# A change to a kernel

A Trainium2 kernel in raw Bass for eight cores. Each change is traced through the code before it is run; then its result is given, and at the end why.

## The inputs

From the reference program:

~~~python
D_MODEL = 1024
BATCH = 8
SEQ = 4096
DEPTH = 1
DA_HEADS = 4
DA_V_DIM = D_MODEL // (2 * DA_HEADS)
DA_HEAD_DIM = DA_V_DIM // 2
A_QK = DA_HEADS * 2 * DA_HEAD_DIM
A_V = DA_HEADS * DA_V_DIM
Q_BLOCK = 128
GLA_HEADS = 4
GLA_DV = D_MODEL // (2 * GLA_HEADS)
GLA_DK = GLA_DV // 2
B_QK = GLA_HEADS * GLA_DK
B_V = GLA_HEADS * GLA_DV
GLA_GATE_RANK = 16
GLA_TAU = 16.0
GLA_CHUNK = 64
RMS_EPS = 1e-6
SPLITS = (A_QK, A_QK, A_V, A_V,
          B_QK, B_QK, B_V, B_V, GLA_GATE_RANK,
          D_MODEL, D_MODEL)
D_IN = sum(SPLITS)
kernel_name = 'hybrid_diffattn_gla_gated_merge'
def setup_inputs(seed: int = 0) -> dict:
    key = jax.random.key(seed)
    ks = jax.random.split(key, 16)
    L = DEPTH
    nrm = jax.random.normal
    f32 = jnp.float32
    return {
        'x': nrm(ks[0], (BATCH, SEQ, D_MODEL), f32),
        'g_pre': 1.0 + 0.05 * nrm(ks[1], (L, D_MODEL), f32),
        'w_in': nrm(ks[2], (L, D_MODEL, D_IN), f32) * D_MODEL ** -0.5,
        'lam_q1': 0.1 * nrm(ks[3], (L, DA_HEAD_DIM), f32),
        'lam_k1': 0.1 * nrm(ks[4], (L, DA_HEAD_DIM), f32),
        'lam_q2': 0.1 * nrm(ks[5], (L, DA_HEAD_DIM), f32),
        'lam_k2': 0.1 * nrm(ks[6], (L, DA_HEAD_DIM), f32),
        'g_sub_a': 1.0 + 0.05 * nrm(ks[7], (L, DA_V_DIM), f32),
        'w_alpha': nrm(ks[8], (L, GLA_GATE_RANK, B_QK), f32) * GLA_GATE_RANK ** -0.5,
        'b_alpha': 0.1 * nrm(ks[9], (L, B_QK), f32),
        'g_sub_b': 1.0 + 0.05 * nrm(ks[10], (L, GLA_DV), f32),
        'w_up_a': nrm(ks[11], (L, A_V, D_MODEL), f32) * A_V ** -0.5,
        'w_up_b': nrm(ks[12], (L, B_V, D_MODEL), f32) * B_V ** -0.5,
        'w_out': nrm(ks[13], (L, D_MODEL, D_MODEL), f32) * D_MODEL ** -0.5,
        'g_post': 1.0 + 0.05 * nrm(ks[14], (L, D_MODEL), f32),
    }
~~~

## The kernel

This version passes the check below. Parts that the changes do not touch are left out, as marked.

~~~python
import math
from contextlib import ExitStack
import numpy as np
import ml_dtypes
import concourse.bass as bass
import concourse.mybir as mybir
from concourse.bass_utils import run_bass_kernel_spmd
F32 = mybir.dt.float32
BF16 = mybir.dt.bfloat16
I32 = mybir.dt.int32
AF = mybir.ActivationFunctionType
ALU = mybir.AluOpType
AX = mybir.AxisListType
S = 4096
D = 1024
T = 512
NT = S // T
DIN = 5648
EPS = 1e-6
LAM_INIT = 0.8 - 0.6 * math.exp(-0.3 * 0)
SLOPES = [2.0 ** (-8.0 * (h + 1) / 4) for h in range(4)]
C_QA, C_KA, C_VA, C_ZA, C_QB, C_VB, C_ZB, C_LR, C_GA, C_GB = 0, 512, 1024, 1536, 2048, 2560, 3072, 3584, 3600, 4624
W_QA, W_KA, W_VA, W_ZA, W_QK, W_VB, W_ZB, W_G, W_U, W_O = 0, 1, 2, 3, 4, 5, 6, 7, 11, 13
PLAIN_COL = {W_QA: C_QA, W_KA: C_KA, W_VA: C_VA, W_ZA: C_ZA, W_QK: C_QB, W_VB: C_VB, W_ZB: C_ZB}
NCHUNK = 15
EXP_SHIFT = 20.0
NORM_Q, NORM_K = 2.5, 160.0
UNDERFLOW = 104.0
REACH = [min(S, math.ceil((2.0 * math.sqrt(NORM_Q * NORM_K) + UNDERFLOW) / s / 128.0 + 127.0 / 128.0) - 1) for s in SLOPES]
ENGS = ("pe", "act", "dve", "pool", "sp")
SEM_LAT = 0.15
class _Buf:
    __slots__ = ("pool", "seq", "i", "users", "left", "before")
    def __init__(self, pool, seq):
        self.pool = pool
        self.seq = seq
        self.i = None
        self.users = []
        self.left = 0
        self.before = ()
# ... lines 41 to 43 left out
class _Prog:
    def __init__(self):
        self.ops = []
        self.last_writer = {}
        self.readers = {}
        self.stream = None
        self.work = {}
        self.early = {}
        self.pools, self.fifo, self.made, self.given, self.base, self.limit = {}, {}, {}, {}, {}, {}
    def pool(self, name, n, fifo=True, early=0):
        self.pools[name] = [None] * (n + early)
        self.base[name] = n
        self.limit[name] = None
        self.fifo[name] = fifo
        self.made[name] = 0
        self.given[name] = 0
    def close(self, name):
        self.limit[name] = self.made[name]
    def at(self, *stream):
        self.stream = stream
    def buf(self, pool):
        self.made[pool] += 1
        return _Buf(pool, self.made[pool] - 1)
    def op(self, alts, fn, reads=(), writes=(), dma=None, nbytes=0, mode=None, atom=None, claim=(), after=(), table=None):
        o = _Op()
        o.alts, o.fn, o.eng = alts, fn, None
        o.is_dma, o.nbytes = dma is not None, nbytes
        o.sem, o.val, o.needs_inc = dma, 0, o.is_dma
        o.idx, o.mode, o.atom, o.table = len(self.ops), mode, atom, table
        o.stream = self.stream
        o.prio = self.work.get(o.stream, 0.0)
        if "pe" in alts:
            self.work[o.stream] = o.prio + alts["pe"][0]
        o.succ, o.start, o.fin, o.ready = [], 0.0, 0.0, 0.0
        deps = {}
        for k in reads:
            w = self.last_writer.get(k)
            if w is not None:
                deps[w.idx] = (w, 0)
        for k in writes:
            for r in self.readers.get(k, ()):
                deps.setdefault(r.idx, (r, 1))
            w = self.last_writer.get(k)
            if w is not None and deps.get(w.idx, (w, 9))[1] != 0:
                deps[w.idx] = (w, 2)
        deps.pop(o.idx, None)
        o.deps = list(deps.values())
        pre = {}
        for k in after:
            for r in self.readers.get(k, ()):
                pre[r.idx] = r
            w = self.last_writer.get(k)
            if w is not None:
                pre[w.idx] = w
        o.pre = [r for i, r in pre.items() if i not in deps]
        o.bufs = []
        if self.early:
            for k in list(reads) + list(writes):
                b = k[0] if isinstance(k, tuple) else k
                if isinstance(b, _Buf) and b.pool in self.early:
                    self.readers.setdefault(self.early[b.pool], []).append(o)
        for k in list(reads) + list(writes) + list(claim):
            b = k[0] if isinstance(k, tuple) else k
            if isinstance(b, _Buf) and b not in o.bufs:
                o.bufs.append(b)
                b.users.append(o)
                b.left += 1
        for k in reads:
            self.readers.setdefault(k, []).append(o)
        for k in writes:
            self.last_writer[k] = o
            self.readers[k] = []
        self.ops.append(o)
        return o
# ... lines 118 to 142 left out
        def place(pool, n):
            late = self.limit[pool] is not None and self.given[pool] >= self.limit[pool]
            free_at = []
            for i, b in enumerate(pools[pool][:self.base[pool]] if late else pools[pool]):
                if b is None:
                    free_at.append((0.0, i))
                elif b.left == 0:
                    free_at.append((max(u.fin for u in b.users) + SEM_LAT, i))
            if len(free_at) <= n:
                return None, 0.0
            t, i = sorted(free_at)[n]
            return i, t
# ... lines 155 to 245 left out
    def report(self, avail):
        for nm, bs in self.pools.items():
            print(nm, [(b.seq, b.left, b.users[0].idx) if b else None for b in bs], "given", self.given[nm])
        for e in ENGS:
            for x in avail[e][:5]:
                print(e, x.idx, [(b.pool, b.seq, b.i) for b in x.bufs])
    def emit(self, block_engines, sem_of):
        ops = self.ops
        def waits(o, d, kind):
            if d.is_dma or d.eng != o.eng:
                return True
            return o.eng in ("act", "dve", "pool")
        for o in ops:
            for d, kind in o.deps:
                if not d.is_dma and waits(o, d, kind):
                    d.needs_inc = True
        cnt = dict.fromkeys(ENGS, 0)
# ... lines 263 to 274 left out
        for n, o in enumerate(ops):
            kn = known[o.eng]
            need = []
            for d in sorted((d for d, kind in o.deps if waits(o, d, kind)), key=lambda d: -at_issue[d.idx][0]):
                if kn.get(id(d.sem), 0) >= d.val:
                    continue
# ... lines 281 to 289 left out
            def body(e):
                for o in my_ops:
                    need = {}
                    for sem, v in waits_of[o.idx]:
                        need[id(sem)] = (sem, max(v, need.get(id(sem), (None, 0))[1]))
                    for sem, v in need.values():
                        e.wait_ge(sem, v)
                    ins = o.fn(e)
                    if o.needs_inc and ins is not None:
                        ins.then_inc(o.sem, 16 if o.is_dma else 1)
            return body
        for eng_name, deco in block_engines.items():
            deco(make(eng_name))
def _pe(n):
    return {"pe": (max(n / 2400.0 + 0.0025, 0.025), 0.17)}
def _dve(n, rate=1.0, scalars=0):
    return (0.068 + 0.06 * scalars + n / rate / 960.0, 0.095)
def _act(n, psum=False):
    return ((0.051 if psum else 0.093) + n / 1200.0, 0.115)
def _pool(n):
    return (0.25 + n / 350.0, 0.05)
def _build(ntiles=NT):
    nc = bass.Bass("TRN2", target_bir_lowering=False, dynamic_dma_scratch_size=1024)
    def din(name, shape, dt=F32):
        return nc.dram_tensor(name, shape, dt, kind="ExternalInput").ap()
    x = din("x", [S, D])
    w_in = din("w_in", [D, DIN])
    w_up = [din("w_up_a", [512, D]), din("w_up_b", [512, D])]
    w_out = din("w_out", [D, D])
    w_alpha = din("w_alpha", [16, 256])
    smalls_d = din("smalls", [128, 12])
    lamv_d = din("lamv", [128, 256])
    gpost_d = din("gpost", [128, D])
    ident_d = din("ident", [128, 128], BF16)
    tri_d = din("tri4", [128, 512], BF16)
    ef_d = din("eftab", [128, 8])
    rmask_d = din("resetmask", [128, 512], BF16)
    out = nc.dram_tensor("out", [S, D], F32, kind="ExternalOutput").ap()
    wsc = nc.dram_tensor("wsc", [NCHUNK, 128, 4096], BF16).ap()
    with ExitStack() as es:
        def SB(name, shape, dt):
            return es.enter_context(nc.sbuf_tensor("sb_" + name, shape, dt))
        def PSM(name, shape, dt):
            return es.enter_context(nc.psum_tensor("ps_" + name, shape, dt))
        KT = SB("KT", [128, 4, S], BF16)
        V = SB("V", [128, 4 * NT, 4, 130], BF16)
        NW = 3
        NWX = 1
        vx = V[:, 2 * NT:4 * NT, :, :].rearrange("p g h c -> p (g h c)")
        wbuf = [SB(f"wbuf{i}", [128, 4096], BF16) for i in range(NW)] + [None]
        wlr = SB("wlr", [128, 8, 128], BF16)
        walpha = SB("walpha", [128, 256], BF16)
        xr = [SB(f"xr{i}", [128, 1024], F32) for i in range(2)]
        xa = [SB(f"xa{i}", [128, 1024], F32) for i in range(2)] + xr
        hT = [SB(f"hT{i}", [128, 8, T], BF16) for i in range(2)]
        QT = [SB(f"QT{i}", [128, 4, T], BF16) for i in range(2)]
        szA = SB("szA", [128, 4, T], BF16)
# ... lines 347 to 352 left out
        wbuf[NW] = yT.rearrange("p a b -> p (a b)")
        hT.append(vx[:, 0:4096].rearrange("p (a b) -> p a b", a=8))
        gaT = [gaT, vx[:, 4096:6144].rearrange("p (a b) -> p a b", a=4)]
        gbT += [vx[:, 6144:8192].rearrange("p (a b) -> p a b", a=4)]
        NTMP = 5
        tmp = [SB(f"tmp{i}", [128, T], F32) for i in range(NTMP)]
        gl = SB("gl", [128, 2, T], F32)
        cum = SB("cum", [128, 2, T], F32)
        qtT = SB("qtT", [128, 2, 2, T], BF16)
# ... lines 362 to 364 left out
        gatedB = [SB(f"gatedB{i}", [128, T], BF16) for i in range(2)]
        lrT = SB("lrT", [128, T], BF16)
        state = SB("state", [128, 2, 128], F32)
        ste = SB("ste", [128, 2, 128], F32)
        stbf = SB("stbf", [128, 2, 128], BF16)
        eblast = SB("eblast", [128, 2, 4], F32)
        ATs = SB("ATs", [128, T], BF16)
        NPT = 4
        PT = [SB(f"PT{i}", [128, 2, T], BF16) for i in range(NPT)]
        NO = 4
        oaf = [SB(f"oaf{i}", [128, 128], F32) for i in range(NO)]
        otmp = [SB(f"otmp{i}", [128, 128], F32) for i in range(2)]
        ident = SB("ident", [128, 128], BF16)
        tri4 = SB("tri4", [128, T], BF16)
        eft = SB("eft", [128, 8], F32)
        rmask = SB("rmask", [128, T], BF16)
        gpost = SB("gpost", [128, D], F32)
        smalls = SB("smalls", [128, 12], F32)
        scq = SB("scq", [128, 8], F32)
        scu = SB("scu", [128, 2], F32)
        lams = SB("lams", [128, 8], F32)
        mhalf = SB("mhalf", [128, 4], F32)
        nbal = SB("nbal", [128, 2], F32)
        NST = 4
        statA, statF, statB, statE = ([SB(f"stat{c}{i}", [128, 12], F32) for i in range(NST)] for c in "AFBE")
        ones = SB("ones", [128, 128], BF16)
        blk = SB("blk", [128, 2], BF16)
        nrm = SB("nrm", [128, 2, 16], F32)
        nok = SB("nok", [128, 32], F32)
        ncnt = SB("ncnt", [128, 2], F32)
        ncb = SB("ncb", [128, 2], BF16)
        flag = SB("flag", [128, 2], I32)
        lamv = tmp[0][:, 0:256]
        lamt = tmp[0][:, 256:384]
        wlr_st = tmp[1][:, 0:128].rearrange("p (kc c) -> p kc c", kc=8)
        walpha_st = tmp[1][0:16, 128:384]
        NSTG = 8
        stg = [KT[:, i // 2, 2048 + (i % 2) * 1024:2048 + (i % 2 + 1) * 1024].bitcast(F32) for i in range(NSTG)]
        qk = PSM("qk", [128, 4, 512], F32)
        acc = [PSM(f"acc{i}", [128, 512], F32) for i in range(2)]
        NPG = 2
        pg = [PSM(f"pg{i}", [128, 512], F32) for i in range(NPG)]
        sems = {}
        def sem_of(name):
            if name not in sems:
                sems[name] = es.enter_context(nc.semaphore("s_" + name))
            return sems[name]
# ... lines 412 to 414 left out
        def program(sparse):
            P = _Prog()
            for nm, n in (("pg", NPG), ("w", NW), ("xa", 2), ("xr", 2), ("hb", 2), ("tmp", NTMP), ("PT", NPT), ("oaf", NO), ("otmp", 2),
                          ("statA", NST), ("statF", NST), ("statB", NST), ("statE", NST), ("stg", NSTG - 4), ("gatedB", 2)):
                P.pool(nm, n, nm not in ("pg", "tmp"), {"w": NWX, "xa": 2, "hb": 4, "stg": 4}.get(nm, 0))
            def hx(t):
                return 2 if t == 0 else t % 2
            def yx(t):
                return 1 if t == 1 else 0
            def yv(t, j):
                return KT[:, 2 + j // 4, 2048 + (j % 4) * T:2048 + (j % 4 + 1) * T] if t == 1 else yT[:, j, :]
            def gx(t):
                return 1 if t == 0 else 0
            def ptr(b):
                return pg[b.i][:, :].bitcast(BF16).rearrange("p (n c) -> p n c", c=128)
            def load(fn_out, src, sem, writes, nbytes, reads=()):
                return P.op({"sp": (0.38, 0.0)}, lambda e: e.dma_start(out=fn_out(), in_=src), reads=reads, writes=writes, dma=sem,
                            nbytes=nbytes)
            def copy(out_f, in_f, reads, writes, n, psum=True, bf_in=False, engs=("dve", "act")):
                alts = {}
                if "dve" in engs:
                    alts["dve"] = _dve(n, (2.0 if bf_in else 1.0) if psum else 2.0)
                if "act" in engs:
                    alts["act"] = _act(n, psum)
                if "pool" in engs:
                    alts["pool"] = _pool(n)
                def fn(e):
                    if e is nc.scalar:
                        return e.activation(out=out_f(), in_=in_f(), func=AF.Copy)
                    return e.tensor_copy(out=out_f(), in_=in_f())
                return P.op(alts, fn, reads=reads, writes=writes)
            def mm(out_f, lhsT, rhs, start, stop, n, reads, writes, mode="full", atom=None, claim=(), after=(), **kw):
                lf = lhsT if callable(lhsT) else (lambda: lhsT)
                rf = rhs if callable(rhs) else (lambda: rhs)
                return P.op(_pe(n), lambda e: e.matmul(out=out_f(), lhsT=lf(), rhs=rf(), start=start, stop=stop, **kw),
                            reads=reads, writes=writes, mode=mode, atom=atom, claim=claim, after=after)
            def transpose(out_f, in_f, reads, writes, after=()):
                return P.op(_pe(128), lambda e: e.transpose(out=out_f(), in_=in_f(), identity=ident[:]), reads=list(reads) + ["ident"],
                            writes=writes, mode="full", after=after)
            def dma_transpose(out_f, in_f, reads, writes, nbytes):
                return P.op({"sp": (0.38, 0.0)}, lambda e: e.dma_start_transpose(out=out_f(), in_=in_f()), reads=reads, writes=writes,
                            dma=lambda: "tr_" + writes[0], nbytes=2 * nbytes)
            consts = ((ident[:], ident_d, "ident", 0), (smalls[:], smalls_d, "smalls", 0),
                      (eft[:], ef_d, "eft", 1), (lamv, lamv_d, "lamv", 1), (walpha_st, w_alpha, "wast", 1), (tri4[:], tri_d, "tri4", 1),
                      (rmask[:], rmask_d, "rmask", 1),
                      (wlr_st, w_in[:, C_LR:C_LR + 16].rearrange("(kc p) c -> p kc c", p=128), "wlrst", 1), (gpost[:], gpost_d, "gpost", 2))
            for n in range(3):
                P.at((-3, -0.95, -0.3)[n], 0)
                keys = []
                for dst, src, key, m in consts:
                    if m == n:
                        load(lambda dst=dst: dst, src, lambda n=n: f"cst{n}", [key], 60000)
                        keys.append(key)
                for k in keys:
                    P.last_writer[k] = P.ops[-1]
            P.at(-0.95, 0)
            setup = {"lamv": P.buf("tmp"), "w": P.buf("tmp")}
            b_lam, b_w = setup["lamv"], setup["w"]
            b_lam.i, b_w.i = 0, 1
            P.pools["tmp"][0], P.pools["tmp"][1] = b_lam, b_w
            def small(eng, n, fn, reads, writes):
                return P.op({eng: _pool(n) if eng == "pool" else (_act(n) if eng == "act" else _dve(n))}, fn, reads=reads, writes=writes)
            small("pool", 4, lambda e: e.memset(mhalf[:], -0.5), [], ["mhalf"])
            small("pool", 256, lambda e: e.memset(state[:], 0.0), [], ["state"])
            small("pool", 128, lambda e: e.memset(stbf[:], 0.0), [], ["stbf"])
            if sparse:
                small("pool", 128, lambda e: e.memset(ones[:], 1.0), [], ["ones"])
                small("pool", 32, lambda e: e.memset(nrm[:], 0.0), [], ["nrm0", "nrm1"])
                for m in range(2):
                    for mm_ in range(2):
                        small("dve", 1, lambda e, m=m, mm_=mm_: e.memset(blk[64 * m:64 * m + 64, mm_:mm_ + 1], float(m == mm_)), [], [f"blk{m}{mm_}"])
            small("pool", 1024, lambda e: e.memset(qtT[:], 0.0), [], ["qtT0", "qtT1"])
            def v_ef(half):
                for par in range(2):
                    vv = V[:, half * 2 * NT:(half + 1) * 2 * NT, :, 128].rearrange("p (g two) h -> p g two h", two=2)[:, :, par, :]
                    small("dve", 64, lambda e, vv=vv, par=par: e.tensor_copy(out=vv, in_=eft[:, par * 4:par * 4 + 4].unsqueeze(1).to_broadcast([128, NT, 4])),
                          ["eft"], [f"Vef{half}{par}"] + ([f"hT2_{s}" for s in range(4)] + [f"gaT1{s}" for s in range(4)] + [f"gbT2{s}" for s in range(4)] if half else []))
            v_ef(0)
            small("dve", 64, lambda e: e.tensor_tensor(out=lamt[:, 0:64], in0=lamv[:, 0:64], in1=lamv[:, 64:128], op=ALU.mult),
                  ["lamv", b_lam], ["lamt0"])
            small("dve", 64, lambda e: e.tensor_tensor(out=lamt[:, 64:128], in0=lamv[:, 128:192], in1=lamv[:, 192:256], op=ALU.mult),
                  ["lamv", b_lam], ["lamt1"])
            small("dve", 128, lambda e: e.reduce_sum(out=lams[:, 0:2], in_=lamt.rearrange("p (a b) -> p a b", a=2), axis=AX.X),
                  ["lamt0", "lamt1", b_lam], ["lams01"])
            small("act", 2, lambda e: e.activation(out=lams[:, 2:4], in_=lams[:, 0:2], func=AF.Exp), ["lams01"], ["lams23"])
            small("dve", 1, lambda e: e.tensor_tensor(out=lams[:, 4:5], in0=lams[:, 3:4], in1=lams[:, 2:3], op=ALU.subtract), ["lams23"], ["nlam0"])
            small("dve", 1, lambda e: e.tensor_scalar(out=lams[:, 5:6], in0=lams[:, 4:5], scalar1=-LAM_INIT, scalar2=None, op0=ALU.add),
                  ["nlam0"], ["nlam"])
            small("dve", 2, lambda e: e.tensor_scalar(out=nbal[:], in0=smalls[:, 10:12], scalar1=-1.0, scalar2=None, op0=ALU.mult),
                  ["smalls"], ["nbal"])
            small("dve", 8, lambda e: e.tensor_scalar(out=scq[:], in0=smalls[:, 0:8], scalar1=0.125, scalar2=None, op0=ALU.mult), ["smalls"], ["scq"])
            small("dve", 1, lambda e: e.tensor_scalar(out=scu[:, 0:1], in0=smalls[:, 8:9], scalar1=(1.0 - LAM_INIT) * 0.5, scalar2=None, op0=ALU.mult),
                  ["smalls"], ["scu0"])
            small("dve", 1, lambda e: e.tensor_scalar(out=scu[:, 1:2], in0=smalls[:, 9:10], scalar1=0.5, scalar2=None, op0=ALU.mult), ["smalls"], ["scu1"])
            small("pool", 512, lambda e: e.memset(wlr[:], 0.0), [], ["wlr"])
            small("pool", 256, lambda e: e.memset(walpha[:], 0.0), [], ["walpha"])
            small("dve", 256, lambda e: e.tensor_copy(out=walpha[0:16, :], in_=walpha_st), ["wast", b_w], ["walpha"])
            small("dve", 128, lambda e: e.tensor_tensor(out=wlr[:, :, 0:16], in0=wlr_st, in1=smalls[:, 0:8].unsqueeze(2).to_broadcast([128, 8, 16]), op=ALU.mult),
                  ["wlrst", "smalls", b_w], ["wlr"])
            def fill(t):
                P.at(t, t + 1, "fill")
            converted = set()
            WB = [-0.2] * 3 + [0.5] * 4 + [2.2] * 8
            def piece(w, k, c, src, rearr, scale, skey):
                b = P.buf("stg")
                P.op({"sp": (0.38, 0.0)}, lambda e: e.dma_start(out=stg[b.i] if rearr is None else stg[b.i].rearrange("p (a c) -> p a c", a=rearr), in_=src),
                     writes=[b], dma=lambda: f"stg{b.i}", nbytes=262144, claim=[w])
                def fn(e):
                    dst = wbuf[w.i][:, k * 512:(k + 1) * 512]
                    if e is nc.scalar:
                        return e.activation(out=dst, in_=stg[b.i], func=AF.Copy, scale=scale)
                    return e.tensor_scalar(out=dst, in0=stg[b.i], scalar1=scale, scalar2=None, op0=ALU.mult)
                P.op({"dve": _dve(512, 2.0, 1), "act": (0.6, 0.115), "pool": (1.2, 0.05)}, fn, reads=[b, "stgdone"] + skey, writes=[(w, k)])
            def acquire(c):
                if c not in converted:
                    return convert(c)
                w = P.buf("w")
                P.op({"sp": (0.38, 0.0)}, lambda e: e.dma_start(out=wbuf[w.i][:, :], in_=wsc[c]), reads=[f"wsc{c}"],
                     writes=[(w, k) for k in range(8)], dma=lambda: f"wld{w.i}", nbytes=1 << 20)
                return w
            def convert(c, stretch=None):
# ... lines 536 to 557 left out
                return w
            def group(b, n, reads, lhs, rhs, count=512, claim=(), after=(), out_f=None, last=(), mode="full"):
                for kc in range(n):
                    mm(out_f or (lambda: pg[b.i][:, :]), lambda kc=kc: lhs(kc), lambda kc=kc: rhs(kc), kc == 0, kc == n - 1, count,
                       reads if kc in (0, n - 1) else [], [b] + (list(last) if kc == n - 1 else []), mode=mode, claim=claim if kc == 0 else (),
                       after=after if kc == 0 else ())
            def wk(w):
                return [(w, k) for k in range(8)]
            def fm(w, t, col, b, claim=(), after=(), last=()):
                group(b, 8, wk(w) + [f"hT{hx(t)}_{s}" for s in range(4)], lambda kc: wbuf[w.i][:, kc * 512 + col:kc * 512 + col + 128],
                      lambda kc: hT[hx(t)][:, kc, :], claim=claim, after=after, last=last)
            def tm(w, t, s, b, claim=(), after=()):
                group(b, 8, wk(w) + [f"hT{hx(t)}_{s}"], lambda kc: hT[hx(t)][:, kc, s * 128:(s + 1) * 128],
                      lambda kc: wbuf[w.i][:, kc * 512:(kc + 1) * 512], claim=claim, after=after)
            def stage_a(t):
                P.at(t - 0.6, t - 0.15, "a") if t > 1 else P.at((-2, -0.5)[t], (-1, -0.3)[t], "a")
                for s in range(4):
# ... lines 575 to 588 left out
                    if t > 1:
                        dma_transpose(lambda t=t, s=s: hT[hx(t)][:, :, s * 128:(s + 1) * 128], lambda h=h: hb[h.i][:, :], [h], [f"hT{hx(t)}_{s}"], 262144)
                        continue
                    b = P.buf("pg")
                    for kc in range(8):
                        transpose(lambda kc=kc, b=b: ptr(b)[:, kc, :], lambda kc=kc, h=h: hb[h.i][:, kc * 128:(kc + 1) * 128], [h], [b],
                                  after=[f"hT{hx(t)}_{s}"])
                    copy(lambda t=t, s=s: hT[hx(t)][:, :, s * 128:(s + 1) * 128], lambda b=b: ptr(b), [b], [f"hT{hx(t)}_{s}"], 1024, bf_in=True)
            def silu(w, t, s, dst, key):
                b, z = P.buf("pg"), P.buf("tmp")
                tm(w, t, s, b, claim=[z], after=[f"{key}{s}"])
                P.op({"act": _act(512, True)}, lambda e: e.activation(out=tmp[z.i][:], in_=pg[b.i][:], func=AF.Tanh, scale=0.5), table="tanh", reads=[b], writes=[z])
                P.op({"dve": _dve(512)}, lambda e: e.scalar_tensor_tensor(out=dst[:, s, :], in0=tmp[z.i][:], scalar=1.0, in1=pg[b.i][:], op0=ALU.add,
                                                                         op1=ALU.mult), reads=[b, z], writes=[f"{key}{s}"])
            def b_qa(w, t):
                for j in range(4):
                    b = P.buf("pg")
                    fm(w, t, j * 128, b, after=[f"QT{t % 2}_{j}"])
                    copy(lambda j=j: QT[t % 2][:, j, :], lambda b=b: pg[b.i][:], [b], [f"QT{t % 2}_{j}"], 512)
                norms(0, lambda j: QT[t % 2][:, j, :], [f"QT{t % 2}_{j}" for j in range(2)])
            def norms(of, src, keys):
                if not sparse:
                    return
                z, b = P.buf("tmp"), P.buf("pg")
                sq = lambda: tmp[z.i][:].bitcast(BF16).rearrange("p (j c) -> p j c", j=2)
                for j in range(2):
                    P.op({"pool": (1.3, 0.1)}, lambda e, j=j: e.tensor_tensor(out=sq()[:, j, :], in0=src(j), in1=src(j), op=ALU.mult),
                         reads=[keys[j]], writes=[(z, j)])
                for n in range(8):
                    mm(lambda n=n: pg[b.i][:, 2 * n:2 * n + 2], lambda n=n: sq()[:, n // 4, (n % 4) * 128:(n % 4 + 1) * 128], blk[:], True, True, 64,
                       [(z, 0), (z, 1), "blk00", "blk01", "blk10", "blk11"], [b], claim=[z])
                P.op({"dve": _dve(16)}, lambda e: e.tensor_tensor(out=nrm[:, of, :], in0=nrm[:, of, :], in1=pg[b.i][:, 0:16], op=ALU.max),
                     reads=[b, f"nrm{of}"], writes=[f"nrm{of}"])
            def verdict():
                for of, bound in enumerate((NORM_Q, NORM_K)):
                    P.op({"dve": _dve(16)}, lambda e, of=of, bound=bound: e.tensor_scalar(
                        out=nok[:, of * 16:of * 16 + 16], in0=nrm[:, of, :], scalar1=bound, scalar2=None, op0=ALU.is_le),
                        reads=[f"nrm{of}"], writes=[f"nok{of}"])
                P.op({"dve": _dve(32)}, lambda e: e.reduce_sum(out=ncnt[:], in_=nok[:].rearrange("p (a b) -> p a b", a=2), axis=AX.X),
                     reads=["nok0", "nok1"], writes=["ncnt"])
                P.op({"dve": _dve(2)}, lambda e: e.tensor_copy(out=ncb[:], in_=ncnt[:]), reads=["ncnt"], writes=["ncb"])
                b = P.buf("pg")
                mm(lambda: pg[b.i][:, 0:2], ones[:], ncb[:], True, True, 64, ["ones", "ncb"], [b])
                P.op({"dve": _dve(2)}, lambda e: e.tensor_scalar(out=ncnt[:], in0=pg[b.i][:, 0:2], scalar1=2048.0, scalar2=None, op0=ALU.not_equal),
                     reads=[b], writes=["ncnt"])
                P.op({"dve": _dve(1)}, lambda e: e.tensor_tensor(out=flag[:, 0:1], in0=ncnt[:, 0:1], in1=ncnt[:, 1:2], op=ALU.max),
                     reads=["ncnt"], writes=["flag"])
            def b_ka(w, t):
                for j in range(4):
                    b = P.buf("pg")
                    fm(w, t, j * 128, b)
                    copy(lambda j=j: KT[:, j, t * T:(t + 1) * T], lambda b=b: pg[b.i][:], [b], [f"KT{j}_{t}"] + (["stgdone"] + [f"yT1_{i}" for i in range(8)] if t == 4 else []), 512)
                norms(1, lambda j: KT[:, j, t * T:(t + 1) * T], [f"KT{j}_{t}" for j in range(2)])
                if sparse and t == ntiles - 1:
                    verdict()
            def b_va(w, t):
                if t == 4:
                    v_ef(1)
                for s in range(4):
                    b = P.buf("pg")
                    tm(w, t, s, b)
                    g = 4 * t + s
                    P.op({"dve": _dve(512)}, lambda e, g=g, b=b: e.tensor_tensor(
                        out=V[:, g, :, 0:128], in0=pg[b.i][:].rearrange("p (h c) -> p h c", h=4),
                        in1=eft[:, (g % 2) * 4:(g % 2) * 4 + 4].unsqueeze(2).to_broadcast([128, 4, 128]), op=ALU.mult),
                        reads=[b, "eft", f"Vef{g // (2 * NT)}{g % 2}"], writes=[f"V{g}"])
            def stage_batt(t, ws):
                for i, (c, f) in enumerate(((W_QA, b_qa), (W_KA, b_ka), (W_VA, b_va))):
                    if i == len(ws):
                        ws.append(acquire(c))
                    f(ws[i], t)
            def stage_za(t):
                w = acquire(W_ZA)
                for s in range(4):
                    silu(w, t, s, szA, "szA")
            def stage_glaproj(t):
                w = acquire(W_VB)
                for s in range(4):
                    b = P.buf("pg")
                    tm(w, t, s, b, after=[f"vb{s}"])
                    copy(lambda s=s: vb[:, s, :], lambda b=b: pg[b.i][:], [b], [f"vb{s}"], 512)
                P.at(t + 0.3, t + 0.5, "g")
                b = P.buf("pg")
                group(b, 8, ["wlr"] + [f"hT{hx(t)}_{s}" for s in range(4)], lambda kc: wlr[:, kc, :], lambda kc: hT[hx(t)][:, kc, :],
                      after=["lrT"], out_f=lambda b=b: pg[b.i][:, :])
                copy(lambda: lrT[:, :], lambda b=b: pg[b.i][:, :], [b], ["lrT"], 512)
                for c in range(2):
                    b = P.buf("pg")
                    mm(lambda b=b: pg[b.i][:], walpha[:, c * 128:(c + 1) * 128], lrT[:, :], True, True, 512, ["walpha", "lrT"], [b], after=[f"gl{c}"])
                    P.op({"act": (0.57, 0.115)}, lambda e, c=c, b=b: e.activation(out=gl[:, c, :], in_=pg[b.i][:], func=AF.Exp, scale=-1.0,
                                                                                  bias=nbal[:, c:c + 1]), reads=[b, "nbal"], writes=[f"gl{c}"])
                P.op({"act": _act(1024)}, lambda e: e.activation(out=gl[:, :, :], in_=gl[:, :, :], func=AF.Ln, bias=1.0, scale=1.0), table="ln",
                     reads=["gl0", "gl1"], writes=["gl0", "gl1"])
                for c in range(2):
                    P.op({"dve": (1.12, 0.095)}, lambda e, c=c: e.tensor_tensor_scan(out=cum[:, c, :], data0=rmask[:, :], data1=gl[:, c, :], initial=0.0,
                                                                               op0=ALU.mult, op1=ALU.add), reads=[f"gl{c}", "rmask"], writes=[f"cum{c}"])
                P.op({"act": _act(1024)}, lambda e: e.activation(out=gl[:, :, :], in_=cum[:, :, :], func=AF.Exp, scale=-1.0 / 16.0),
                     reads=["cum0", "cum1"], writes=["gl0", "gl1"])
                P.op({"act": _act(1024)}, lambda e: e.activation(out=cum[:, :, :], in_=cum[:, :, :], func=AF.Exp, scale=1.0 / 16.0),
                     reads=["cum0", "cum1"], writes=["cum0", "cum1"])
                P.op({"dve": _dve(8)}, lambda e: e.tensor_copy(out=eblast[:], in_=gl[:, :, :].rearrange("p c (s j) -> p c s j", j=128)[:, :, :, 127]),
                     reads=["gl0", "gl1"], writes=["eblast"])
                fill(t)
                w = acquire(W_QK)
# ... lines 693 to 759 left out
            def stage_att(t):
# ... lines 761 to 763 left out
                for h, u in units:
                    U = 2 * t + u
# ... lines 766 to 780 left out
                pts = {}
                def qk_slot(n, half, atom, other=None):
                    (h, u, diag), segs, _ = slots[n]
                    q0 = u * 256
# ... lines 785 to 806 left out
                        def tri(e):
                            v = PT[pt.i][:].rearrange("p m (b c) -> p m b c", c=128)[:, :, 0:4:2, :]
                            return e.affine_select(out=v, in_=v, pattern=[[0, 2], [0, 2], [1, 128]], compare_op=ALU.is_ge, fill=0.0, base=0,
                                                   channel_multiplier=-1)
# ... lines 811 to 851 left out
                def to_gat(a):
                    dma_transpose(lambda: gaT[gx(t)][:, :, a * 128:(a + 1) * 128], lambda: gatedA[:, a, :], [f"gA{a}_{x}" for x in range(4)],
                                  [f"gaT{gx(t)}{a}"] + (["hbdone"] if t == 0 else []), 131072)
# ... lines 855 to 860 left out
            def stage_e(ts, phase):
                fill(phase)
                wg = wu = None
                for j in range(8):
                    if j % 2 == 0:
                        wg = acquire(W_G + j // 2)
                    if j % 4 == 0:
                        wu = acquire(W_U + j // 4)
                    for t in ts:
                        e_column(t, j, wg, wu)
# ... lines 871 to 937 left out
            for t in range(ntiles + 1):
# ... lines 939 to 956 left out
                if 1 <= t and t + 1 < ntiles:
                    stage_a(t + 1)
                    fill(t)
                    stage_batt(t + 1, [])
            P.op({"sp": (0.05, 0.0)}, lambda e: None, reads=[f"out{g}" for g in range(4 * ntiles)] + [f"wsc{c}" for c in range(NCHUNK)], writes=["end"])
            P.schedule()
            return P
        fast, full = program(True), program(False)
        _build.span = fast.span
        with nc.Block() as block:
            fast.emit({"pe": block.tensor, "act": block.scalar, "dve": block.vector, "pool": block.gpsimd, "sp": block.sync}, sem_of)
        away = nc.values_load(flag[0:1, 0:1], skip_runtime_bounds_check_because="it is compared with zero alone")
        with nc.If(away):
            with nc.Block() as block:
                full.emit({"pe": block.tensor, "act": block.scalar, "dve": block.vector, "pool": block.gpsimd, "sp": block.sync},
                          lambda name: sem_of("g_" + name))
        nc.end_ifs()
        _build.sbuf_left = nc.sbuf_bytes_remaining
    return nc
def _host_consts():
    bf = ml_dtypes.bfloat16
    k = np.arange(128)[:, None]
    q = np.arange(128)[None, :]
    tri = (q >= k).astype(np.float32)
    ef = np.zeros((128, 8), np.float32)
    for par in range(2):
        for h in range(4):
            ef[:, par * 4 + h] = np.exp(SLOPES[h] * (np.arange(128) + 128.0 * par - 255.0))
    rmask = np.ones((128, 512), np.float32)
    rmask[:, ::128] = 0.0
    return {
        "ident": np.eye(128, dtype=np.float32).astype(bf),
        "tri4": np.tile(tri, (1, 4)).astype(bf),
        "eftab": ef,
        "resetmask": rmask.astype(bf),
    }
_CACHE = {}
def kernel(x, g_pre, w_in, lam_q1, lam_k1, lam_q2, lam_k2, g_sub_a, w_alpha, b_alpha, g_sub_b, w_up_a, w_up_b, w_out, g_post):
    f = np.float32
    x = np.asarray(x, f)
    if "nc" not in _CACHE:
        _CACHE["nc"] = _build()
    nc = _CACHE["nc"]
    smalls = np.zeros((128, 12), f)
    smalls[:, 0:8] = np.asarray(g_pre, f)[0].reshape(8, 128).T
    smalls[:, 8] = np.asarray(g_sub_a, f)[0]
    smalls[:, 9] = np.asarray(g_sub_b, f)[0]
    smalls[:, 10:12] = np.asarray(b_alpha, f)[0].reshape(2, 128).T
    lamv = np.concatenate([np.asarray(v, f)[0] for v in (lam_q1, lam_k1, lam_q2, lam_k2)])[None, :].repeat(128, 0)
    shared = {
        "w_in": np.ascontiguousarray(np.asarray(w_in, f)[0]),
        "w_up_a": np.ascontiguousarray(np.asarray(w_up_a, f)[0]),
        "w_up_b": np.ascontiguousarray(np.asarray(w_up_b, f)[0]),
        "w_out": np.ascontiguousarray(np.asarray(w_out, f)[0]),
        "w_alpha": np.ascontiguousarray(np.asarray(w_alpha, f)[0]),
        "smalls": smalls,
        "lamv": np.ascontiguousarray(lamv),
        "gpost": np.ascontiguousarray(np.asarray(g_post, f)[0][None, :].repeat(128, 0)),
    }
    shared.update(_host_consts())
    in_maps = [dict(shared, x=np.ascontiguousarray(x[b])) for b in range(8)]
    res = run_bass_kernel_spmd(nc, in_maps, core_ids=list(range(8)))
    return np.stack([res.results[b]["out"] for b in range(8)], axis=0).astype(np.float32)
~~~

## The check

Each version is built for the chip and then run in the instruction-level simulator with its race detector on. The run must end, and the outputs must be finite and agree with the reference within bounds. A version can fail by a data race, a semaphore race, a deadlock, NaN or inf, wrong values, a read of memory that it has not written, or a refusal by the build. The simulator fills memory that was never written with NaN and refuses most reads of bytes that still belong to an earlier tile.

## Change 1, to the kernel above

~~~diff
--- before.py
+++ after.py
@@ -316,13 +316,13 @@
     w_in = din("w_in", [D, DIN])
     w_up = [din("w_up_a", [512, D]), din("w_up_b", [512, D])]
     w_out = din("w_out", [D, D])
-    w_alpha = din("w_alpha", [16, 256])
+    w_alpha = din("w_alpha", [128, 256])
     smalls_d = din("smalls", [128, 12])
     lamv_d = din("lamv", [128, 256])
     gpost_d = din("gpost", [128, D])
-    ident_d = din("ident", [128, 128], BF16)
+    ident_d = din("ident", [128, 160], BF16)
     tri_d = din("tri4", [128, 512], BF16)
-    ef_d = din("eftab", [128, 8])
+    ef_d = din("eftab", [128, 9])
     rmask_d = din("resetmask", [128, 512], BF16)
     out = nc.dram_tensor("out", [S, D], F32, kind="ExternalOutput").ap()
     wsc = nc.dram_tensor("wsc", [NCHUNK, 128, 4096], BF16).ap()
@@ -337,7 +337,7 @@
         NWX = 1
         vx = V[:, 2 * NT:4 * NT, :, :].rearrange("p g h c -> p (g h c)")
         wbuf = [SB(f"wbuf{i}", [128, 4096], BF16) for i in range(NW)] + [None]
-        wlr = SB("wlr", [128, 8, 128], BF16)
+        wlr = SB("wlr", [128, 8, 32], BF16)
         walpha = SB("walpha", [128, 256], BF16)
         xr = [SB(f"xr{i}", [128, 1024], F32) for i in range(2)]
         xa = [SB(f"xa{i}", [128, 1024], F32) for i in range(2)] + xr
@@ -374,9 +374,9 @@
         NO = 4
         oaf = [SB(f"oaf{i}", [128, 128], F32) for i in range(NO)]
         otmp = [SB(f"otmp{i}", [128, 128], F32) for i in range(2)]
-        ident = SB("ident", [128, 128], BF16)
+        ident = SB("ident", [128, 160], BF16)
         tri4 = SB("tri4", [128, T], BF16)
-        eft = SB("eft", [128, 8], F32)
+        eft = SB("eft", [128, 9], F32)
         rmask = SB("rmask", [128, T], BF16)
         gpost = SB("gpost", [128, D], F32)
         smalls = SB("smalls", [128, 12], F32)
@@ -388,16 +388,16 @@
         NST = 4
         statA, statF, statB, statE = ([SB(f"stat{c}{i}", [128, 12], F32) for i in range(NST)] for c in "AFBE")
         ones = SB("ones", [128, 128], BF16)
-        blk = SB("blk", [128, 2], BF16)
-        nrm = SB("nrm", [128, 2, 16], F32)
-        nok = SB("nok", [128, 32], F32)
-        ncnt = SB("ncnt", [128, 2], F32)
+        nrm = SB("nrm", [128, NT], F32)
+        nok = SB("nok", [128, NT], F32)
+        ncnt = SB("ncnt", [128, 1], F32)
         ncb = SB("ncb", [128, 2], BF16)
         flag = SB("flag", [128, 2], I32)
         lamv = tmp[0][:, 0:256]
         lamt = tmp[0][:, 256:384]
         wlr_st = tmp[1][:, 0:128].rearrange("p (kc c) -> p kc c", kc=8)
-        walpha_st = tmp[1][0:16, 128:384]
+        walpha_st = tmp[1][:, 128:384]
+        sq = gl.rearrange("p c t -> p (c t)").bitcast(BF16).rearrange("p (j t) -> p j t", j=4)
         NSTG = 8
         stg = [KT[:, i // 2, 2048 + (i % 2) * 1024:2048 + (i % 2 + 1) * 1024].bitcast(F32) for i in range(NSTG)]
         qk = PSM("qk", [128, 4, 512], F32)
@@ -449,7 +449,7 @@
                 return P.op(_pe(n), lambda e: e.matmul(out=out_f(), lhsT=lf(), rhs=rf(), start=start, stop=stop, **kw),
                             reads=reads, writes=writes, mode=mode, atom=atom, claim=claim, after=after)
             def transpose(out_f, in_f, reads, writes, after=()):
-                return P.op(_pe(128), lambda e: e.transpose(out=out_f(), in_=in_f(), identity=ident[:]), reads=list(reads) + ["ident"],
+                return P.op(_pe(128), lambda e: e.transpose(out=out_f(), in_=in_f(), identity=ident[:, 0:128]), reads=list(reads) + ["ident"],
                             writes=writes, mode="full", after=after)
             def dma_transpose(out_f, in_f, reads, writes, nbytes):
                 return P.op({"sp": (0.38, 0.0)}, lambda e: e.dma_start_transpose(out=out_f(), in_=in_f()), reads=reads, writes=writes,
@@ -479,10 +479,7 @@
             small("pool", 128, lambda e: e.memset(stbf[:], 0.0), [], ["stbf"])
             if sparse:
                 small("pool", 128, lambda e: e.memset(ones[:], 1.0), [], ["ones"])
-                small("pool", 32, lambda e: e.memset(nrm[:], 0.0), [], ["nrm0", "nrm1"])
-                for m in range(2):
-                    for mm_ in range(2):
-                        small("dve", 1, lambda e, m=m, mm_=mm_: e.memset(blk[64 * m:64 * m + 64, mm_:mm_ + 1], float(m == mm_)), [], [f"blk{m}{mm_}"])
+                small("pool", 2, lambda e: e.memset(ncb[:], 0.0), [], ["ncb"])
             small("pool", 1024, lambda e: e.memset(qtT[:], 0.0), [], ["qtT0", "qtT1"])
             def v_ef(half):
                 for par in range(2):
@@ -507,8 +504,7 @@
                   ["smalls"], ["scu0"])
             small("dve", 1, lambda e: e.tensor_scalar(out=scu[:, 1:2], in0=smalls[:, 9:10], scalar1=0.5, scalar2=None, op0=ALU.mult), ["smalls"], ["scu1"])
             small("pool", 512, lambda e: e.memset(wlr[:], 0.0), [], ["wlr"])
-            small("pool", 256, lambda e: e.memset(walpha[:], 0.0), [], ["walpha"])
-            small("dve", 256, lambda e: e.tensor_copy(out=walpha[0:16, :], in_=walpha_st), ["wast", b_w], ["walpha"])
+            small("dve", 256, lambda e: e.tensor_copy(out=walpha[:], in_=walpha_st), ["wast", b_w], ["walpha"])
             small("dve", 128, lambda e: e.tensor_tensor(out=wlr[:, :, 0:16], in0=wlr_st, in1=smalls[:, 0:8].unsqueeze(2).to_broadcast([128, 8, 16]), op=ALU.mult),
                   ["wlrst", "smalls", b_w], ["wlr"])
             def fill(t):
@@ -605,42 +601,43 @@
                     b = P.buf("pg")
                     fm(w, t, j * 128, b, after=[f"QT{t % 2}_{j}"])
                     copy(lambda j=j: QT[t % 2][:, j, :], lambda b=b: pg[b.i][:], [b], [f"QT{t % 2}_{j}"], 512)
-                norms(0, lambda j: QT[t % 2][:, j, :], [f"QT{t % 2}_{j}" for j in range(2)])
-            def norms(of, src, keys):
-                if not sparse:
-                    return
-                z, b = P.buf("tmp"), P.buf("pg")
-                sq = lambda: tmp[z.i][:].bitcast(BF16).rearrange("p (j c) -> p j c", j=2)
-                for j in range(2):
-                    P.op({"pool": (1.3, 0.1)}, lambda e, j=j: e.tensor_tensor(out=sq()[:, j, :], in0=src(j), in1=src(j), op=ALU.mult),
-                         reads=[keys[j]], writes=[(z, j)])
-                for n in range(8):
-                    mm(lambda n=n: pg[b.i][:, 2 * n:2 * n + 2], lambda n=n: sq()[:, n // 4, (n % 4) * 128:(n % 4 + 1) * 128], blk[:], True, True, 64,
-                       [(z, 0), (z, 1), "blk00", "blk01", "blk10", "blk11"], [b], claim=[z])
-                P.op({"dve": _dve(16)}, lambda e: e.tensor_tensor(out=nrm[:, of, :], in0=nrm[:, of, :], in1=pg[b.i][:, 0:16], op=ALU.max),
-                     reads=[b, f"nrm{of}"], writes=[f"nrm{of}"])
+            def squares(t):
+                srcs = [(QT[t % 2][:, j, :], f"QT{t % 2}_{j}") for j in range(2)] + [(KT[:, j, t * T:(t + 1) * T], f"KT{j}_{t}") for j in range(2)]
+                for n, (src, key) in enumerate(srcs):
+                    P.op({"pool": (1.3, 0.1)}, lambda e, n=n, src=src: e.tensor_tensor(out=sq[:, n, :], in0=src, in1=src, op=ALU.mult),
+                         reads=[key], writes=[f"gl{n // 2}"])
+            def decay(t):
+                b = P.buf("pg")
+                keys = [f"hT{hx(t)}_{s}" for s in range(4)] + ["wlr"] + (["ident", "gl0", "gl1"] if sparse else [])
+                rounds = 3 if sparse else 2
+                for r in range(rounds):
+                    for j in range(4):
+                        last = j == 3
+                        lhs, rhs = (wlr[:, 4 * r + j, :], hT[hx(t)][:, 4 * r + j, :]) if r < 2 else (ident[:, 128:160], sq[:, j, :])
+                        P.op({"pe": (512 / 2400.0 + 0.0025 if last else 0.004, 0.17)},
+                             lambda e, lhs=lhs, rhs=rhs, j=j, r=r, b=b: e.matmul(
+                                 out=pg[b.i][32 * j:32 * j + 32, :], lhsT=lhs, rhs=rhs, start=r == 0, stop=r == rounds - 1,
+                                 tile_position=(0, 32 * j), skip_group_check=True),
+                             reads=keys, writes=[b], mode="col32", atom=("decay", t), after=["lrT"] if r == j == 0 else [])
+                copy(lambda: lrT[:, :], lambda b=b: pg[b.i][:, :], [b], ["lrT"], 512)
+                if sparse:
+                    P.op({"dve": _dve(512)}, lambda e, b=b: e.reduce_max(out=nrm[:, t:t + 1], in_=pg[b.i][:, :], axis=AX.X), reads=[b], writes=[f"nrm{t}"])
+                    if t == ntiles - 1:
+                        verdict()
             def verdict():
-                for of, bound in enumerate((NORM_Q, NORM_K)):
-                    P.op({"dve": _dve(16)}, lambda e, of=of, bound=bound: e.tensor_scalar(
-                        out=nok[:, of * 16:of * 16 + 16], in0=nrm[:, of, :], scalar1=bound, scalar2=None, op0=ALU.is_le),
-                        reads=[f"nrm{of}"], writes=[f"nok{of}"])
-                P.op({"dve": _dve(32)}, lambda e: e.reduce_sum(out=ncnt[:], in_=nok[:].rearrange("p (a b) -> p a b", a=2), axis=AX.X),
-                     reads=["nok0", "nok1"], writes=["ncnt"])
-                P.op({"dve": _dve(2)}, lambda e: e.tensor_copy(out=ncb[:], in_=ncnt[:]), reads=["ncnt"], writes=["ncb"])
+                P.op({"dve": _dve(8)}, lambda e: e.tensor_scalar(out=nok[:], in0=nrm[:], scalar1=eft[:, 8:9], scalar2=None, op0=ALU.is_le),
+                     reads=["eft"] + [f"nrm{t}" for t in range(ntiles)], writes=["nok"])
+                P.op({"dve": _dve(8)}, lambda e: e.reduce_sum(out=ncnt[:], in_=nok[:], axis=AX.X), reads=["nok"], writes=["ncnt"])
+                P.op({"dve": _dve(1)}, lambda e: e.tensor_copy(out=ncb[:, 0:1], in_=ncnt[:]), reads=["ncnt"], writes=["ncb"])
                 b = P.buf("pg")
                 mm(lambda: pg[b.i][:, 0:2], ones[:], ncb[:], True, True, 64, ["ones", "ncb"], [b])
-                P.op({"dve": _dve(2)}, lambda e: e.tensor_scalar(out=ncnt[:], in0=pg[b.i][:, 0:2], scalar1=2048.0, scalar2=None, op0=ALU.not_equal),
-                     reads=[b], writes=["ncnt"])
-                P.op({"dve": _dve(1)}, lambda e: e.tensor_tensor(out=flag[:, 0:1], in0=ncnt[:, 0:1], in1=ncnt[:, 1:2], op=ALU.max),
-                     reads=["ncnt"], writes=["flag"])
+                P.op({"dve": _dve(1)}, lambda e: e.tensor_scalar(out=flag[:, 0:1], in0=pg[b.i][:, 0:1], scalar1=128.0 * NT, scalar2=None, op0=ALU.not_equal),
+                     reads=[b], writes=["flag"])
             def b_ka(w, t):
                 for j in range(4):
                     b = P.buf("pg")
                     fm(w, t, j * 128, b)
                     copy(lambda j=j: KT[:, j, t * T:(t + 1) * T], lambda b=b: pg[b.i][:], [b], [f"KT{j}_{t}"] + (["stgdone"] + [f"yT1_{i}" for i in range(8)] if t == 4 else []), 512)
-                norms(1, lambda j: KT[:, j, t * T:(t + 1) * T], [f"KT{j}_{t}" for j in range(2)])
-                if sparse and t == ntiles - 1:
-                    verdict()
             def b_va(w, t):
                 if t == 4:
                     v_ef(1)
@@ -668,10 +665,9 @@
                     tm(w, t, s, b, after=[f"vb{s}"])
                     copy(lambda s=s: vb[:, s, :], lambda b=b: pg[b.i][:], [b], [f"vb{s}"], 512)
                 P.at(t + 0.3, t + 0.5, "g")
-                b = P.buf("pg")
-                group(b, 8, ["wlr"] + [f"hT{hx(t)}_{s}" for s in range(4)], lambda kc: wlr[:, kc, :], lambda kc: hT[hx(t)][:, kc, :],
-                      after=["lrT"], out_f=lambda b=b: pg[b.i][:, :])
-                copy(lambda: lrT[:, :], lambda b=b: pg[b.i][:, :], [b], ["lrT"], 512)
+                if sparse:
+                    squares(t)
+                decay(t)
                 for c in range(2):
                     b = P.buf("pg")
                     mm(lambda b=b: pg[b.i][:], walpha[:, c * 128:(c + 1) * 128], lrT[:, :], True, True, 512, ["walpha", "lrT"], [b], after=[f"gl{c}"])
@@ -978,14 +974,18 @@
     k = np.arange(128)[:, None]
     q = np.arange(128)[None, :]
     tri = (q >= k).astype(np.float32)
-    ef = np.zeros((128, 8), np.float32)
+    ef = np.full((128, 9), 3e38, np.float32)
+    for j in range(4):
+        ef[32 * j + 16:32 * j + 18, 8] = (NORM_Q, NORM_Q, NORM_K, NORM_K)[j]
+    head = np.zeros((128, 32), np.float32)
+    head[:64, 16] = head[64:, 17] = 1.0
     for par in range(2):
         for h in range(4):
             ef[:, par * 4 + h] = np.exp(SLOPES[h] * (np.arange(128) + 128.0 * par - 255.0))
     rmask = np.ones((128, 512), np.float32)
     rmask[:, ::128] = 0.0
     return {
-        "ident": np.eye(128, dtype=np.float32).astype(bf),
+        "ident": np.concatenate([np.eye(128, dtype=np.float32), head], axis=1).astype(bf),
         "tri4": np.tile(tri, (1, 4)).astype(bf),
         "eftab": ef,
         "resetmask": rmask.astype(bf),
@@ -1002,13 +1002,16 @@
     smalls[:, 8] = np.asarray(g_sub_a, f)[0]
     smalls[:, 9] = np.asarray(g_sub_b, f)[0]
     smalls[:, 10:12] = np.asarray(b_alpha, f)[0].reshape(2, 128).T
+    walpha = np.zeros((128, 256), f)
+    for j in range(4):
+        walpha[32 * j:32 * j + 16] = np.asarray(w_alpha, f)[0]
     lamv = np.concatenate([np.asarray(v, f)[0] for v in (lam_q1, lam_k1, lam_q2, lam_k2)])[None, :].repeat(128, 0)
     shared = {
         "w_in": np.ascontiguousarray(np.asarray(w_in, f)[0]),
         "w_up_a": np.ascontiguousarray(np.asarray(w_up_a, f)[0]),
         "w_up_b": np.ascontiguousarray(np.asarray(w_up_b, f)[0]),
         "w_out": np.ascontiguousarray(np.asarray(w_out, f)[0]),
-        "w_alpha": np.ascontiguousarray(np.asarray(w_alpha, f)[0]),
+        "w_alpha": walpha,
         "smalls": smalls,
         "lamv": np.ascontiguousarray(lamv),
         "gpost": np.ascontiguousarray(np.asarray(g_post, f)[0][None, :].repeat(128, 0)),
~~~

### Trace

1. Hunks in order.
- DRAM shapes: `w_alpha` [128,256], `ident` [128,160], `eftab` [128,9].
- `wlr` shrinks to [128,8,32].
- SBUF `ident` and `eft` follow the DRAM shapes.
- `blk` goes; `nrm`, `nok` become [128,8], `ncnt` [128,1]; `walpha_st` spans 128 partitions; `sq` aliases `gl`.
- `transpose` uses `ident[:, 0:128]`.
- Memsets of `nrm` and `blk` go; a memset of `ncb` is added.
- The memset of `walpha` goes; the copy fills the whole tile.
- `norms` is replaced by `squares` and `decay`; `verdict` is rewritten and called from `decay`.
- `stage_glaproj` calls `squares(t)` and `decay(t)`.
- Host: bounds column, `head` columns, replicated `walpha`.

2. Setup writers. `walpha_st = tmp[1][:, 128:384]` lies beside `wlr_st` (columns 0:128) and is loaded whole under "wast"; the copy reads ["wast", b_w] and covers all of `walpha`, so the removed memset leaves no gap. `wlr` is zeroed whole, then columns 0:16 are written, both under "wlr", which gives a write-after-write wait from Pool to DVE. `ncb` column 1 comes from the new memset, column 0 from `verdict`, both under "ncb". `nrm` has eight columns and trips t=0..7 write one each before `nok` reads all eight keys.

3. Does `sq` fit and is it ordered? `gl` is 2×512 fp32 = 4096 B per partition = 2048 bf16 = 4×512. Rows n=0,1 occupy bytes 0..2047, which is `gl[:,0,:]`; n=2,3 are `gl[:,1,:]`. `writes=[f"gl{n // 2}"]` matches. The first write depends on earlier readers of gl0 (the `eblast` copy, the scan). The `decay` matmuls read "gl0", "gl1", whose last writers are n=1 and n=3; these depend on n=0 and n=2 as previous writers, and `waits` returns True for pool on pool. The later Exp writes `gl{c}` and so depends on the twelve matmuls as readers. Readers of `gl` in the rest of stage_glaproj and stage_gla are left out.

4. Sources of `squares`. `QT[t % 2]` and `KT{j}_{t}` are read by key. The main loop is left out, but the printed tail issues `stage_batt(t + 1, [])` in trip t, ahead of tile t+1's stages. QT of tile t+2 is traced in trip t+1, after the squares of tile t have registered as readers, provided `stage_glaproj(t)` is traced by trip t; the printed lines do not show that call. All operands are SBUF bf16, legal for GpSimd.

5. Accumulation in `decay`. Round 0 writes partitions 0:32, 32:64, 64:96, 96:128 of one bank with `start=True`, chunks kc=0..3. Does a later start clear an earlier group? The Trainium skill, "PSUM — Partial Sum Buffer", states that a first matmul clears the bits of the bank only on the quadrants it writes, and that groups in different quadrants are independent. Each j owns one quadrant, with M=32 filling it. Round 1 adds kc=4..7; round 2 adds `ident[:, 128:160]` against `sq[:, j, :]`. `tile_position=(0, 32 * j)` equals the output's start partition, operands start at partition 0, and all four are column tiles of one row tile, which the same page allows in one bank. N=512 fp32 fills the bank exactly.

6. Values. In quadrant j, rows 0:16 hold chunks j and 4+j of the low-rank projection; `head` is zero in columns 0:16, so round 2 adds nothing there. Rows 16, 17 hold the sums of squares; `wlr` is zero there. The next matmul contracts 128 partitions of `lrT` with `walpha`, which repeats `w_alpha` at rows 32j..32j+15 and is zero elsewhere, so the four partial sums add up and the finite norm rows are multiplied by zero. The four partials are rounded to bf16 separately, a rounding of the same order as before. In the full program `rounds` is 2 and rows 16:32 are written zeros.

7. Verdict count. `nok` is 128×8; other rows compare against 3e38 and give 1. `ncnt` is at most 8, exact in bf16; the ones matmul sums to 128×8 = 1024 = `128.0 * NT`. Quadrants 0, 1 carry QT with NORM_Q, quadrants 2, 3 carry KT with NORM_K, matching the order of `srcs`. The pointer scalar `eft[:, 8:9]` starts at partition 0 like `nrm`. `flag` is int32 in SBUF written from a PSUM input, one PSUM operand only.

8. Neighbours of the new `reduce_max`. Two ops now read the same bank after the matmuls:
`copy(lambda: lrT[:, :], lambda b=b: pg[b.i][:, :], [b], ["lrT"], 512)` and
`e.reduce_max(out=nrm[:, t:t + 1], in_=pg[b.i][:, :], ...), reads=[b], writes=[f"nrm{t}"]`.
What orders them? In `op`, a read adds a dependency only on `last_writer`, here the twelfth matmul. The writes are "lrT" and `nrm{t}`, which share nothing, and `reduce_max` has no `after` or `atom`. No edge joins the two. The passing pattern in `silu` differs: its DVE op has `reads=[b, z]` and z is written by the ScalarE op, so the two PSUM reads are chained. No such key exists here.

9. Which engine takes the copy? The default is `engs=("dve", "act")`; the costs are `_dve(512, 1.0)` = 0.068+0.533 = 0.60 and `_act(512, True)` = 0.051+0.427 = 0.48. `schedule` is left out, so the choice is not shown. If DVE takes it, both reads sit on one engine and no two engines meet. If ScalarE takes it, ScalarE waits on the PE semaphore, DVE waits on the same value, and both read all four quadrants of bank `pg[b.i]`. The PSUM page says that a ScalarE read with a VectorE read on one bank and quadrant collides, reads against reads included, with wrong data for the readers. The choice is made for t=0..7 in the sparse program, and ScalarE is the cheaper alternative each time. An incidental order needs some other semaphore: the copy's other dependency is the previous reader of "lrT", a matmul, and `op` gives the reduce none. One trip in eight with ScalarE suffices.

10. Remaining places. Pool "pg" has two slots; `decay` holds one until both readers finish, `verdict` takes one afterwards, and neither reader needs another slot, so no cycle forms. The `atom` of twelve matmuls depends on Pool squares that need no PE work inside the atom. The removed blocks took with them only waits on `blk`, `nrm0/1` and the tmp buffer z. SBUF shrinks by about 1.5 KiB through `wlr`. Whether the builder accepts `skip_group_check` cannot be read from the printed lines; the Trainium skill does not say.

11. Weighing. Values, aliasing and accumulation close. The open item is step 8: two readers of one PSUM bank with no edge between them, on different engines whenever the copy lands on ScalarE, which is likely on at least one trip. It is possible rather than certain, since an all-DVE assignment or a detector that ignores read against read would let the run pass. A build refusal of the tiled matmul ranks lower. The forecast is a PSUM bank conflict between the `lrT` copy and `reduce_max`.

Verdict before the run: it fails with a data race (chance of passing: 30 in 100).

### Result

The version failed with a data race.

~~~text
PsumBankConflict: PSUM bank conflict (core 0): DVE READ(ps_pg1) and the earlier Activation READ(ps_pg1) both use PSUM bank 7, partitions 0-31, and nothing orders them: the earlier instruction is Activation instruction #96 and engine DVE is only synchronized with Activation instructions through #94.
Prior Instruction I-10908 : ACT Activation out=[dt.bfloat16@sb_lrT_set:[[512, 128], [1, 512]]] in=[dt.float32@ps_pg1_set:[[512, 128], [1, 512]], 0, 1, 0] func=ActivationFunctionType.Copy  update:S[s_act]++1
Current Instruction I-13105 : DVE TensorReduce out=[dt.float32@sb_nrm_set+1:[[8, 128], [1, 1]]] in=[dt.float32@ps_pg1_set:[[512, 128], [1, 512]]] op=AluOpType.max axis=AxisListType.X  update:S[s_dve]++1
~~~

## Trying a fix

Steps 8 and 9 found this fault: the `lrT` copy is Activation I-10908, the `reduce_max` is DVE I-13105, both reading `ps_pg1`, bank 7. `sb_nrm_set+1` makes it t=1; DVE knows Activation only through #94, not #96. Reading "lrT" in the reduce supplies the edge.

~~~diff
--- before.py
+++ after.py
@@ -622,5 +622,5 @@
                 copy(lambda: lrT[:, :], lambda b=b: pg[b.i][:, :], [b], ["lrT"], 512)
                 if sparse:
-                    P.op({"dve": _dve(512)}, lambda e, b=b: e.reduce_max(out=nrm[:, t:t + 1], in_=pg[b.i][:, :], axis=AX.X), reads=[b], writes=[f"nrm{t}"])
+                    P.op({"dve": _dve(512)}, lambda e, b=b: e.reduce_max(out=nrm[:, t:t + 1], in_=pg[b.i][:, :], axis=AX.X), reads=[b, "lrT"], writes=[f"nrm{t}"])
                     if t == ntiles - 1:
                         verdict()
~~~

The copy is the last writer of "lrT", so the reduce waits for it on either engine, in every trip. The reduce also joins the readers of "lrT", and the next tile's copy waits for it; both edges follow program order, so no cycle forms. The new edge may shift the schedule, and a later fault in the tiled matmuls, the verdict or the values may have been hidden. That leaves a moderate risk. Chance of passing: 85 in 100.

The patched version passed the check.

The run confirms that the one added key closes the conflict and that no hidden fault remained for the check; a chip run was not made. The patch cures the fault: the DVE read now waits for the copy's completion. It gives up the overlap of the two reads, and the next copy into `lrT` also waits for the reduce. Another place is the copy itself, with `engs=("dve",)`, which no run tested.

## Why change 1 failed

The deciding rule is in the Trainium skill, "PSUM — Partial Sum Buffer": two engines on one bank and quadrant collide, reads against reads included. Before the change, the bank copied into `lrT` had that copy as its only reader, so either engine was safe. On a chip (not run), that page says overlapping reads raise status 1004 and mostly return wrong data, here in `lrT` and `nrm`.

The trace in hindsight. Step 8 decided it, and step 9 supplied the read-against-read rule. One statement in step 9 is false: "the copy's other dependency is the previous reader of "lrT", a matmul". The `for c in range(2)` loop gives two matmul readers, and `op` also adds the previous writer of "lrT". None of these orders the reduce. Step 3 names the scan among the earlier readers of gl0, but the Exp that writes "gl0" from `cum` has cleared it from `readers`; the squares are ordered after the scan through that Exp. Step 10's "only" is false: the removed lines also took the "pg" buffer of `norms` and the wait on the memset of `walpha`. Steps 3, 4 and 9 rested on left-out lines. The failing run settles step 9's open choice (ScalarE took the copy in the reported trip), step 10's doubt (the build accepted the tiled matmuls) and step 11's doubt (the detector counts two reads). The pass of the patched version bears out step 11's finding that values, aliasing and accumulation close.

To carry over. When a change adds a second reader of one PSUM bank and quadrant under a dependency tracker that links reads only to the last writer, check whether the two readers can land on ScalarE and VectorE, and find the key or semaphore that orders them.
